# Rework of the Vector engine's per-head top-16 ranking: step pairing, scratch layout and order of the place-marking work

A Trainium2 kernel in raw Bass, reviewed for correctness before it was run.

## The reference

~~~python
import math
import jax, jax.numpy as jnp
from jax import lax
import numpy as np
D_MODEL = 1024
BATCH = 1
SEQ = 512
DEPTH = 2
N_MIXERS = 2
N_CONV = (DEPTH + 1) // 2
N_ATTN = DEPTH // 2
CONV_WIDTH = 31
N_HEADS = 16
HEAD_DIM = D_MODEL // N_HEADS
BLOCK_Q = 128
PEER_HEADS = 8
PEER_DQ = 256
PEER_DQH = PEER_DQ // 2
N_KEYS = 128
N_EXPERTS = N_KEYS * N_KEYS
PEER_TOPK = 16
PEER_CHUNK = 128
ADA_CHUNKS = 6
EPS = 1e-6
kernel_name = 'hybrid_conv_stickbreak_peer_adaln'
def _rmsnorm(x, g):
    x32 = x.astype(jnp.float32)
    y = x32 * lax.rsqrt(jnp.mean(x32 * x32, axis=-1, keepdims=True) + EPS)
    return y.astype(x.dtype) * g
def _layernorm(x, g, b):
    x32 = x.astype(jnp.float32)
    mu = jnp.mean(x32, axis=-1, keepdims=True)
    var = jnp.mean(jnp.square(x32 - mu), axis=-1, keepdims=True)
    y = (x32 - mu) * lax.rsqrt(var + EPS)
    return y.astype(x.dtype) * g + b
def _conformer_conv(h, w_in, b_in, w_dw, b_dw, ln_g, ln_b, w_out, b_out):
    a, gate = jnp.split(h @ w_in + b_in, 2, axis=-1)
    u = a * jax.nn.sigmoid(gate)
    u = lax.conv_general_dilated(
        u, w_dw[:, None, :], window_strides=(1,),
        padding=[(CONV_WIDTH - 1, 0)],
        dimension_numbers=('NWC', 'WIO', 'NWC'),
        feature_group_count=D_MODEL) + b_dw
    u = jax.nn.silu(_layernorm(u, ln_g, ln_b))
    return u @ w_out + b_out
def _stick_breaking_attention(h, w_qkv, w_o):
    B, S, _ = h.shape
    qkv = (h @ w_qkv).reshape(B, S, 3, N_HEADS, HEAD_DIM)
    q = jnp.transpose(qkv[:, :, 0], (0, 2, 1, 3))
    k = jnp.transpose(qkv[:, :, 1], (0, 2, 1, 3))
    v = jnp.transpose(qkv[:, :, 2], (0, 2, 1, 3))
    scale = 1.0 / math.sqrt(HEAD_DIM)
    outs = []
    for blk in range(S // BLOCK_Q):
        q0 = blk * BLOCK_Q
        kend = q0 + BLOCK_Q
        qb = q[:, :, q0:kend]
        kb = k[:, :, :kend]
        vb = v[:, :, :kend]
        z = jnp.einsum('bhqd,bhkd->bhqk', qb, kb).astype(jnp.float32) * scale
        t_idx = q0 + jnp.arange(BLOCK_Q)[:, None]
        s_idx = jnp.arange(kend)[None, :]
        mask = s_idx < t_idx
        log_beta = jax.nn.log_sigmoid(z)
        log_1m = jnp.where(mask, -jax.nn.softplus(z), 0.0)
        log_w = log_beta + lax.cumsum(log_1m, axis=3, reverse=True) - log_1m
        a = jnp.where(mask, jnp.exp(log_w), 0.0).astype(vb.dtype)
        outs.append(jnp.einsum('bhqk,bhkd->bhqd', a, vb))
    o = jnp.concatenate(outs, axis=2)
    o = jnp.transpose(o, (0, 2, 1, 3)).reshape(B, S, N_HEADS * HEAD_DIM)
    return o @ w_o
def _peer(h, w_q, sub_keys, u_tab, v_tab):
    B, S, D = h.shape
    T = B * S
    hf = h.reshape(T, D)
    q = (hf @ w_q).reshape(T, PEER_HEADS, 2, PEER_DQH)
    s = jnp.einsum('thcd,hcnd->thcn', q, sub_keys).astype(jnp.float32)
    top_s, top_i = lax.top_k(s, PEER_TOPK)
    cand = (top_s[:, :, 0, :, None] + top_s[:, :, 1, None, :]).reshape(
        T, PEER_HEADS, PEER_TOPK * PEER_TOPK)
    best_s, best_c = lax.top_k(cand, PEER_TOPK)
    i1 = jnp.take_along_axis(top_i[:, :, 0], best_c // PEER_TOPK, axis=-1)
    i2 = jnp.take_along_axis(top_i[:, :, 1], best_c % PEER_TOPK, axis=-1)
    experts = i1 * N_KEYS + i2
    gates = jax.nn.softmax(best_s, axis=-1).astype(h.dtype)
    n_chunk = T // PEER_CHUNK
    hk = PEER_HEADS * PEER_TOPK
    xs = hf.reshape(n_chunk, PEER_CHUNK, D)
    es = experts.reshape(n_chunk, PEER_CHUNK, hk)
    gs = gates.reshape(n_chunk, PEER_CHUNK, hk)
    def chunk(args):
        xc, ec, gc = args
        u_sel = u_tab[ec]
        act = jax.nn.gelu(jnp.einsum('tkd,td->tk', u_sel, xc), approximate=False) * gc
        return jnp.einsum('tk,tkd->td', act, v_tab[ec])
    y = lax.map(chunk, (xs, es, gs))
    return y.reshape(B, S, D)
def setup_inputs(seed: int = 0) -> dict:
    key = jax.random.key(seed)
    ks = jax.random.split(key, 24)
    D = D_MODEL
    n = jax.random.normal
    f = jnp.float32
    inv = D ** -0.5
    return {
        'x': n(ks[0], (BATCH, SEQ, D), f),
        'c': n(ks[1], (BATCH, D), f),
        'ada_w': n(ks[2], (DEPTH, D, ADA_CHUNKS * D), f) * (0.5 * inv),
        'ada_b': n(ks[3], (DEPTH, ADA_CHUNKS * D), f) * 0.01,
        'norm_mix_g': 1.0 + 0.02 * n(ks[4], (DEPTH, D), f),
        'norm_ffn_g': 1.0 + 0.02 * n(ks[5], (DEPTH, D), f),
        'cv_w_in': n(ks[6], (N_CONV, D, 2 * D), f) * inv,
        'cv_b_in': n(ks[7], (N_CONV, 2 * D), f) * 0.01,
        'cv_w_dw': n(ks[8], (N_CONV, CONV_WIDTH, D), f) * CONV_WIDTH ** -0.5,
        'cv_b_dw': n(ks[9], (N_CONV, D), f) * 0.01,
        'cv_ln_g': 1.0 + 0.02 * n(ks[10], (N_CONV, D), f),
        'cv_ln_b': n(ks[11], (N_CONV, D), f) * 0.01,
        'cv_w_out': n(ks[12], (N_CONV, D, D), f) * inv,
        'cv_b_out': n(ks[13], (N_CONV, D), f) * 0.01,
        'sb_w_qkv': n(ks[14], (N_ATTN, D, 3 * N_HEADS * HEAD_DIM), f) * inv,
        'sb_w_o': n(ks[15], (N_ATTN, N_HEADS * HEAD_DIM, D), f) * (N_HEADS * HEAD_DIM) ** -0.5,
        'pk_w_q': n(ks[16], (DEPTH, D, PEER_HEADS * PEER_DQ), f) * inv,
        'pk_keys': n(ks[17], (DEPTH, PEER_HEADS, 2, N_KEYS, PEER_DQH), f) * PEER_DQH ** -0.5,
        'pk_u': n(ks[18], (DEPTH, N_EXPERTS, D), f) * inv,
        'pk_v': n(ks[19], (DEPTH, N_EXPERTS, D), f),
        'final_g': 1.0 + 0.02 * n(ks[20], (D,), f),
    }
def reference(x, c, ada_w, ada_b, norm_mix_g, norm_ffn_g, cv_w_in, cv_b_in, cv_w_dw,
              cv_b_dw, cv_ln_g, cv_ln_b, cv_w_out, cv_b_out, sb_w_qkv, sb_w_o,
              pk_w_q, pk_keys, pk_u, pk_v, final_g):
    c_act = jax.nn.silu(c)
    for i in range(DEPTH):
        mod = (c_act @ ada_w[i] + ada_b[i])[:, None, :]
        sh1, sc1, g1, sh2, sc2, g2 = jnp.split(mod, ADA_CHUNKS, axis=-1)
        h = _rmsnorm(x, norm_mix_g[i]) * (1.0 + sc1) + sh1
        j = i // N_MIXERS
        if i % N_MIXERS == 0:
            m = _conformer_conv(h, cv_w_in[j], cv_b_in[j], cv_w_dw[j], cv_b_dw[j],
                                cv_ln_g[j], cv_ln_b[j], cv_w_out[j], cv_b_out[j])
        else:
            m = _stick_breaking_attention(h, sb_w_qkv[j], sb_w_o[j])
        x = x + g1 * m
        h = _rmsnorm(x, norm_ffn_g[i]) * (1.0 + sc2) + sh2
        x = x + g2 * _peer(h, pk_w_q[i], pk_keys[i], pk_u[i], pk_v[i])
    return _rmsnorm(x, final_g)
_drawn_inputs = setup_inputs
def setup_inputs(seed=0):
    import zlib
    import numpy as np
    out = dict(_drawn_inputs(seed))
    spreads = {}
    factors = {'norm_mix_g': 2.736,
     'cv_b_in': 4.221,
     'cv_b_dw': 3.205,
     'cv_ln_g': 2.922,
     'cv_ln_b': 4.126,
     'cv_b_out': 3.014,
     'final_g': 2.939}
    for name, (base, spread) in spreads.items():
        noise = np.random.default_rng([zlib.crc32(name.encode()), seed]).standard_normal(out[name].shape)
        drawn = base * np.exp(spread * noise) if base else spread * noise
        out[name] = __import__('jax').numpy.asarray(drawn.astype(out[name].dtype))
    for name, factor in factors.items():
        out[name] = (out[name] * factor).astype(out[name].dtype)
    return out
~~~

## The kernel before

This version passed the check below.

Parts that the change does not touch are left out, as marked.

~~~python
from contextlib import ExitStack, contextmanager
import concourse.bass as bass
from concourse import mybir
F32 = mybir.dt.float32
I32 = mybir.dt.int32
U32 = mybir.dt.uint32
U16 = mybir.dt.uint16
BF16 = mybir.dt.bfloat16
ALU = mybir.AluOpType
ACT = mybir.ActivationFunctionType
AX = mybir.AxisListType
P = 128
D = 1024
SEQ = 512
DEPTH = 2
KB = D // P
TILES = SEQ // P
HALF = 2 * P
WIDTH = 31
HEADS = 16
HD = D // HEADS
PAIRS = HEADS // 2
PH = 8
NK = 128
TOPK = 16
PICKS = PH * TOPK
MANY, FEW = 4, 4
CAND = MANY * TOPK + (TOPK - MANY) * FEW
assert (MANY + 1) * (FEW + 1) > TOPK
EPS = 1e-6
LOWEST = -3.0e38
NC = 256
CHUNK = KB * NC
UR = 8
VR = 4
BATCH = 8
BATCHES = PICKS // BATCH
ROUNDS = 2
ROUND = NK // ROUNDS
GROUP = 8
GROUPS = HALF // GROUP
SPARE = 2
QUAD = 4
PER_BATCH = NK // (2 * BATCHES)
COLS = {}
# ... lines 46 to 49 left out
    _at += _n
N_COLS = _at
ADA_CHUNKS = 6 * D // NC
STRIP = 32
STRIPS = P // STRIP
NOW = 8
QKV = [kind * 4 + j for j in range(4) for kind in range(3)]
BEGIN = [8, 0, 4] + QKV[3:]
AMID = (4, 8)
REST = [_i for _i in QKV if _i not in AMID]
FIRST = 6
CHAIN = ([("glu", 0, h, i) for h in range(2) for i in range(8)] +
         [(c, 0, h, i) for c, h, k in (("out", 0, range(4)), ("pk", 0, range(FIRST)), ("out", 1, range(4)),
                                       ("pk", 0, range(FIRST, 8)), ("pk", 1, range(8))) for i in k] +
         [(c, 1, h, i) for c, h, k in (("qkv", 0, BEGIN), ("out", 0, range(4)), ("qkv", 1, AMID), ("pk", 0, range(FIRST)),
                                       ("qkv", 1, REST), ("pk", 0, (FIRST,)), ("out", 1, range(4)),
                                       ("pk", 0, range(FIRST + 1, 8)), ("pk", 1, range(8))) for i in k])
NUMBER = {_c: _n for _n, _c in enumerate(CHAIN)}
LATE, SPARES = 6, 6
BESIDE = ({("glu", 0, 0, _i): [(0, _n) for _n in range(NOW + max(2 * _i - 2, 0), NOW + max(2 * _i, 1))] for _i in range(1, 8)} |
          {("glu", 0, 1, _i): [(0, ADA_CHUNKS - 2 + _i)] for _i in range(2)} |
          {("out", 0, 0, _i): [(1, _i)] for _i in range(3)} | {("out", 0, 0, 3): [(1, 3), (1, 4)]} |
          {("pk", 0, 0, _i): [(1, 5 + _i)] for _i in range(FIRST)} | {("pk", 0, 0, 6): [(1, 11)]})
AHEAD_AT = NUMBER["qkv", 1, 0, BEGIN[0]]
DURING = 64
BEFORE, WITHIN = 3, 4
assert DURING % BATCH == 0 and DURING == PICKS // 2 and PICKS - DURING == (BEFORE + WITHIN + 1) * BATCH
ADA = [_a for _c in CHAIN for _a in BESIDE.get(_c, ())]
OF_ADA = {_a: _n for _n, _a in enumerate(ADA)}
SH1, SC1, G1, SH2, SC2, G2 = range(0, ADA_CHUNKS, D // NC)
class Steps:
    def __init__(self, engine, sem, met):
        self.engine, self.sem, self.met, self.count, self.static = engine, sem, met, 0, 0
    def apart(self):
        self.engine.sem_inc(self.met, 1)
    def __call__(self, instruction):
        instruction.then_inc(self.sem, 1)
        self.count = self.count + 1
        self.static += 1
        self.engine.wait_ge(self.sem, self.count)
    def behind(self, instruction):
        instruction.then_inc(self.sem, 1)
        self.engine.wait_ge(self.sem, self.count)
        self.count = self.count + 1
        self.static += 1
    def free(self, instruction):
        instruction.then_inc(self.sem, 1)
        self.count = self.count + 1
        self.static += 1
    def settle(self):
        self.engine.wait_ge(self.sem, self.count)
    @contextmanager
    def loop(self, times, per, start=0):
        base, static = self.count, self.static
        with self.engine.Fori(start, start + times) as i:
            self.count = i * per + (base - start * per)
            yield i
            assert self.static - static == per, (self.static - static, per)
        self.count, self.static = base + times * per, static + times * per
assert GROUP * ROUND <= 512 and BATCHES % 2 == 0 and SPARE * QUAD == GROUP and QUAD * ROUND == HALF
def build(nc, a, out):
    with ExitStack() as ctx:
        def sb(name, shape, dt=F32):
            return ctx.enter_context(nc.sbuf_tensor(name, shape, dt))
        def ps(name):
            return ctx.enter_context(nc.psum_tensor(name, [P, 512], F32))
        def sem(name):
            return ctx.enter_context(nc.semaphore(name))
        x = sb("x", [P, TILES, D])
        mod_rows = sb("mod_rows", [P, 3 * D])
        g1_row = mod_rows[:, 0:D]
        g2_row = sb("g2_row", [P, D])
        u_rows = sb("u_rows", [P, UR, D])
        v_rows = sb("v_rows", [P, VR, D])
        weights = sb("weights", [P, 2, CHUNK])
        h_rows = sb("h_rows", [P, 2, D])
        h_t = sb("h_t", [P, KB, HALF])
        scratch = sb("scratch", [P, 3 * D])
        region = sb("region", [P, (SPARE + ROUND) * HALF])
        cols = sb("cols", [P, N_COLS])
        mod_cols = sb("mod_cols", [P, 4, KB])
        c_act = sb("c_act", [P, KB])
        c_pad = sb("c_pad", [P, KB, 2 * STRIP - 1])
        ada_rows = sb("ada_rows", [P, NC])
        ada_bias = sb("ada_bias", [ADA_CHUNKS, NC])
        ident = sb("ident", [P, P])
        strips = sb("strips", [P, STRIP])
        ones_mean = sb("ones_mean", [P, P])
        keep_past = sb("keep_past", [P, P])
        not_past = sb("not_past", [P, P])
        zero_row, ones_row = keep_past[0:1, :], not_past[0:1, :]
# ... lines 141 to 145 left out
        pick_idx = sb("pick_idx", [P, 2, PICKS])
        pick_gate = sb("pick_gate", [P, 2, 2, PICKS])
        pick_key = sb("pick_key", [P, 2, 2, PICKS])
        idx_now = sb("idx_now", [P, 2, 2, BATCH], I32)
        dots_acts = sb("dots_acts", [P, 4 * PICKS])
        dots, acts = dots_acts[:, 0:PICKS], dots_acts[:, PICKS:2 * PICKS]
        iota_places = dots_acts[:, :].bitcast(BF16).rearrange("p (k n) -> p k n", k=TOPK)
        top = sb("top", [P, 2, 2, TOPK])
        top_i = sb("top_i", [P, 3, 2, 2, TOPK], U32)
        top_f = sb("top_f", [P, 2, 2, TOPK])
        best_i = sb("best_i", [P, 2, TOPK], U16)
        sixteenth, quarter, low_bits = (sb(n, [P, 2, TOPK], U16) for n in ("sixteenth", "quarter", "low_bits"))
        place_i = sb("place_i", [P, 2, 2, TOPK], U16)
        best_of = sb("best_of", [P, 2, 2, TOPK])
        pre_idx = sb("pre_idx", [P, 2, TOPK])
        gate_max = sb("gate_max", [P, 2, 2, PH])
        gate_sum = sb("gate_sum", [P, 2, 2, PH])
# ... lines 163 to 193 left out
        PAST = WIDTH - 1
        LONG = PAST + SEQ
# ... lines 196 to 200 left out
        final_row = h_rows[:, 0, :]
        rank_room = [region[:, 10240:12288], u_rows[:, 2:4, :].rearrange("p r n -> p (r n)")]
        chosen_of = [r[:, 1024:1536].bitcast(BF16).rearrange("p (k n) -> p k n", k=TOPK) for r in rank_room]
        gates_0 = region[:, SPARE * HALF:].rearrange("p (i t) -> p i t", t=HALF)
        gates_1 = region[:, 0:ROUND * HALF].rearrange("p (q i r) -> p q i r", i=ROUND, r=QUAD)
# ... lines 206 to 209 left out
        UNITS = 2 * HEADS
        AFTER = FIRST
        PROJECTED = ((0, 1), (2,), (3, 4), (5,), (6, 7), (8,), (), ())
# ... lines 213 to 218 left out
        mean_part, var_part = out_e[1][:, HALF:2 * HALF], out_e[2][:, HALF:2 * HALF]
        def col(name, i=None, n=1):
            at, size = COLS[name]
            return cols[:, at:at + size] if i is None else cols[:, i + at:i + at + n]
# ... lines 223 to 265 left out
        LAST = (2, 3, 0, 1)
        CREDIT = 2
        U_CREDIT, V_CREDIT = BATCH, BATCH
        def full(stage, l, h, i):
            return NUMBER[stage, l, h, i] + 1
        def free(stage, l, h, i):
            return CREDIT + NUMBER[stage, l, h, i] + 1
        def half_no(l, h):
# ... lines 274 to 276 left out
        BEGUN = norm_no(1, 0, 0, 0) // 2
# ... lines 278 to 286 left out
        N_NORMS = 4 * 2 * DEPTH
        PK = {(l, h): half_no(l, h) * 8 for l in range(DEPTH) for h in range(2)}
        quarters = [slice(0, KB // 2), slice(KB // 2, KB)]
        block = ctx.enter_context(nc.Block())
        EIGHTH = 8
        ITERS = GROUPS // EIGHTH
        OWN = GROUPS - ITERS
# ... lines 294 to 302 left out
        def _(sp):
# ... lines 304 to 326 left out
            def tables(l):
# ... lines 328 to 332 left out
                for s in range(2):
                    if l == 0:
                        sp.wait_ge(late_used, LATE - 1 + s)
                    else:
                        sp.wait_ge(acc_full, len(CHAIN) - 1 + (len(CHAIN) + s) % 2)
                    u_in_(s, s)
                    v_in_(s, s)
# ... lines 340 to 396 left out
        def _(pool):
# ... lines 398 to 466 left out
            def number_places(l):
                if l:
                    pool.wait_ge(v_used, 2 * l * PICKS + V_CREDIT)
                nc.gpsimd.iota(iota_places, pattern=[[1, TOPK], [0, 4 * TOPK]], base=0, channel_multiplier=0,
                               allow_small_or_imprecise_dtypes=True).then_inc(iota_ready, 1)
            def look_up(l, h, head):
                number = PK[l, h] + head
                tt_op, ts_op, copy = nc.gpsimd.tensor_tensor, nc.gpsimd.tensor_scalar, nc.gpsimd.tensor_copy
                chosen = chosen_of[h]
                here = slice(head * TOPK, (head + 1) * TOPK)
                pool.wait_ge(found, number + 1)
                steps(copy(top_f[:, :, :, :], top_i[:, number % 3]))
                for tc in range(4):
# ... lines 480 to 492 left out
                last.then_inc(looked_up, 1)
                pool.wait_ge(looked_up, number + 1)
            def mask_past(pair):
                for e in range(2):
# ... lines 497 to 544 left out
        def _(pe):
# ... lines 546 to 550 left out
            def chunk_in(stage, l, h, i):
# ... lines 552 to 554 left out
                return weights[:, n % 2, :], acc[m % 2]
            def by_token(stage, l, h, i, lhs, bias=None):
                w, to = chunk_in(stage, l, h, i)
                if bias is not None:
# ... lines 559 to 572 left out
            def pair_norm(h):
                for tt in range(2):
# ... lines 575 to 577 left out
                    for g in range(2):
# ... lines 579 to 582 left out
                        last.then_inc(xn_t_full, 1)
            def norm(l, h, which, between=None):
                for tt in range(2):
                    n = norm_no(l, h, which, tt)
# ... lines 587 to 604 left out
            def normed_columns(l, h, which):
                pe.wait_ge(h_t_ready, norm_no(l, h, which, 1) + 1)
            def ada_chunk(n, chunk, to, first):
                window = STRIP - 1 - n
                for k in range(KB):
# ... lines 610 to 630 left out
            def spread_rows(l, halves, banks):
                if l:
                    pe.wait_ge(*((x_gather, l) if halves[0] else (x_dense, 2 * l)))
                for i in halves:
                    if i >= len(banks):
                        pe.wait_ge(rows_ready, 4 * l + i - len(banks) + 1)
                    for c in range(2):
                        row = (G1, G2)[i // 2] + i % 2 * 2 + c
# ... lines 639 to 658 left out
            def strips_summed(h, to, full, n):
                pe.wait_ge(part_ready, 2 * h + n + 1)
                nc.tensor.matmul(to, strips[:, 0:1].to_broadcast([P, P]), ln_rstd, start=True, stop=True).then_inc(full, 1)
            def mean_sum(h):
                strips_summed(h, mean, mean_full, 0)
            def variance_sum(h):
                strips_summed(h, var, var_full, 1)
            def conv_out(h, i):
# ... lines 667 to 674 left out
                by_token("out", 0, h, i, lhs, b_out_row)
            def score(l, h, i, bank=None):
                n = i + PK[l, h]
                to = mid[i % 2] if bank is None else bank
                pe.wait_ge(acc_free, free("pk", l, h, i))
                pe.wait_ge(scores_ready, n + 1)
                for tt in range(2):
# ... lines 682 to 722 left out
            def first_attention():
                def logits(pair):
                    if pair % 2 == 0:
                        pe.wait_ge(acc_free, free("qkv", 1, 0, 4 + pair // 2))
                    if pair:
                        pe.wait_ge(sigs_ready, 4 * pair)
# ... lines 729 to 745 left out
                def pair_out(pair):
                    if pair % 2 == 0:
                        pe.wait_ge(acc_free, free("qkv", 1, 0, 8 + pair // 2))
                    pe.wait_ge(a_t_ready, 4 * pair + 4)
                    if pair >= 2:
# ... lines 751 to 769 left out
            def second_attention():
                pe.wait_ge(acc_free, free("qkv", 1, 1, QKV[-1]))
                def logits(pair):
                    if pair:
# ... lines 774 to 805 left out
                for pair in range(PAIRS):
# ... lines 807 to 810 left out
                    else:
                        pe.wait_ge(acc_free, free("pk", 1, 0, FIRST))
                    weights_t(pair)
                pair_out(PAIRS - 1)
# ... lines 815 to 985 left out
        def _(act):
# ... lines 987 to 990 left out
            def roots(h, t):
                for tt in range(2):
                    steps(nc.scalar.activation(xn[:, :], x[:, t + tt, :], ACT.Square, accum_out=sumsq[:, h, tt:tt + 1]))
                nc.scalar.activation(root[:, h, :], sumsq[:, h, :], ACT.Sqrt, scale=1.0 / D, bias=eps_col[:, :]).then_inc(root_ready, 1)
            def scaled(h, tt, rows):
                nc.scalar.activation(rows, x[:, 2 * h + tt, :], ACT.Copy, scale=rstd[:, h, tt:tt + 1]).then_inc(xn_ready, 1)
            def squares(l, h, which):
                if which:
                    act.wait_ge(acc_free, free("out", l, h, 3))
                elif l == 0:
                    act.wait_ge(x_in[h], 16)
# ... lines 1002 to 1022 left out
            def pair_norm(h):
# ... lines 1024 to 1026 left out
                for tt in range(2):
                    take_pair(h, tt)
            def norm(l, h, which, between=None, query=None, scores_of=None):
                act.wait_ge(mod_ready, 3 if l else 1 + which)
                act.wait_ge(rstd_ready, root_no(l, h, which) + 1)
# ... lines 1032 to 1150 left out
            def take_q(l, h, i):
                act.wait_ge(acc_full, full("pk", l, h, i))
                nc.scalar.activation(qs[:, i % 2, :], acc[NUMBER["pk", l, h, i] % 2][:, :], ACT.Copy).then_inc(acc_free, 1)
            def take_scores(l, h, i, bank=None):
                act.wait_ge(scores_full, PK[l, h] + i + 1)
                nc.scalar.activation(scores[h][:, :, i * (2 * NK):(i + 1) * (2 * NK)],
# ... lines 1157 to 1176 left out
            def exps(l, h):
                for tt in range(2):
                    j = 2 * half_no(l, h) + tt
                    act.wait_ge(best_ready, j + 1)
                    nc.scalar.activation(pick_gate[:, h, tt, :], pick_gate[:, h, tt, :], ACT.Exp).then_inc(exp_ready, 1)
            def row_gelu(q, b):
                act.wait_ge(dots_ready, b + (q * BATCHES + 1))
# ... lines 1184 to 1319 left out
        def _(dve):
            steps = Steps(dve, dve_steps, dve_waits_met)
            tt_op, ts_op = nc.vector.tensor_tensor, nc.vector.tensor_scalar
            stt_op = nc.vector.scalar_tensor_tensor
            dve.wait_ge(consts_ready, 1)
# ... lines 1325 to 1331 left out
            def begin_columns():
                n = norm_no(1, 0, 0, 0)
                for g in range(2):
                    dve.wait_ge(xn_t_full, 2 * n + g + 1)
                    for j in range(4):
                        k = 4 * g + j
                        last = ts_op(h_t[:, k, 0:P], pair_banks[0][g][:, j * P:(j + 1) * P], mod_cols[:, 1, k:k + 1],
                                     mod_cols[:, 0, k:k + 1], ALU.mult, ALU.add)
                last.then_inc(h_t_ready, 1)
            def spread_columns(part):
                dve.wait_ge(cols_full, part + 1)
                columns = (mid[0], mid[1], acc[1])[part][:, 0:2 * ADA_CHUNKS].rearrange("p (c m k) -> p m k c", c=2, m=6)
                norms = ((0, 0, "g_mix"), (2, 3, "g_ffn"))[part:part + 1] or ((0, 0, "g_mix"), (2, 3, "g_ffn"))
                for to, m, _ in norms:
                    for r in range(2):
                        steps(nc.vector.tensor_copy(mod_cols[:, to + r, :].rearrange("p (k c) -> p k c", c=2), columns[:, m + r]))
                for to, _, g in norms:
                    last = stt_op(out=mod_cols[:, to + 1, :], in0=mod_cols[:, to + 1, :], scalar=1.0,
                                  in1=col(g, part // 2 * KB, KB), op0=ALU.add, op1=ALU.mult)
                last.then_inc(mod_ready, 1)
            def residual(l, h, i):
                m = NUMBER["out", l, h, i]
                dve.wait_ge(acc_full, full("out", l, h, i))
                dve.wait_ge(acc_free, free("out", l, h, i) - 1)
                at = slice(i * NC, (i + 1) * NC)
                both = y_tmp[:, :].rearrange("p (t n) -> p t n", t=2)
                steps(tt_op(both, acc[m % 2][:, :].rearrange("p (t n) -> p t n", t=2),
                            g1_row[:, at].unsqueeze(1).to_broadcast([P, 2, NC]), ALU.mult))
                to = x[:, 2 * h:2 * h + 2, at]
                tt_op(to, to, both, ALU.add).then_inc(acc_free, 1)
                dve.wait_ge(acc_free, free("out", l, h, i))
            def conv(h, i, taps):
                if taps[0] == 0:
                    for k in (2 * i, 2 * i + 1):
                        dve.wait_ge(acc_free, free("glu", 0, h, k))
                    now = u_t[:, 2 * i:2 * i + 2, PAST + h * HALF:PAST + (h + 1) * HALF]
                    steps(tt_op(now, now, c_ts[h][:, 2 * i:2 * i + 2, :], ALU.mult))
                for j in taps:
                    for k in (2 * i, 2 * i + 1):
# ... lines 1371 to 1373 left out
                        if j == 0:
                            steps.behind(ts_op(to, seen, tap, col("b_dw", k), ALU.mult, ALU.add))
                        else:
                            steps.behind(stt_op(out=to, in0=seen, scalar=tap, in1=to, op0=ALU.mult, op1=ALU.add))
                steps.settle()
                if taps[-1] == WIDTH - 1:
                    dve.sem_inc(conv_ready, 1)
            wide = [P, KB // 2, HALF]
            def centre(h):
                dve.wait_ge(mean_full, h + 1)
                for blocks in quarters:
                    tt_op(c_ts[h][:, blocks, :], c_ts[h][:, blocks, :], mean.unsqueeze(1).to_broadcast(wide), ALU.subtract
                          ).then_inc(centred, 1)
            def normalise(h):
                dve.wait_ge(dev_ready, h + 1)
                steps(nc.vector.reciprocal(ln_rstd, ln_rstd))
                for blocks in quarters:
                    tt_op(c_ts[h][:, blocks, :], c_ts[h][:, blocks, :], ln_rstd.unsqueeze(1).to_broadcast(wide), ALU.mult
                          ).then_inc(normed, 1)
            def attention(h, between=None):
                def head_weights(head, par, e):
                    keys = [(2 * h + tt + 1) * P for tt in range(2)]
                    stay, beta = (stay_of[par], beta_of[par]) if h else (near_stay[par], near_beta[par])
                    for tt, n in enumerate(keys):
                        if h:
                            dve.wait_ge(masked, head * 2 + (tt + 1))
                            continue
                        dve.wait_ge(sigs_ready, head * 2 + (tt + 1))
                        own = slice(n - P, n)
                        steps.behind(tt_op(stay[:, e, tt, own], stay[:, e, tt, own], not_past[:, :], ALU.max))
                        steps.behind(tt_op(beta[:, e, tt, own], beta[:, e, tt, own], keep_past[:, :], ALU.mult))
                    for tt, n in enumerate(keys):
                        steps.behind(nc.vector.tensor_tensor_scan(
                            out=stay[:, e, tt, 0:n][:, ::-1], data0=stay[:, e, tt, 0:n][:, ::-1], data1=stay[:, e, tt, 0:n][:, ::-1],
                            initial=1.0, op0=ALU.mult, op1=ALU.bypass))
                    for tt, n in enumerate(keys):
                        if tt:
                            steps.settle()
                        tt_op(beta[:, e, tt, 0:n - 1], beta[:, e, tt, 0:n - 1], stay[:, e, tt, 1:n], ALU.mult).then_inc(a_ready, 1)
                with steps.loop(PAIRS // 2, 8 if h else 24) as i:
                    for par in range(2):
                        for e in range(2):
                            head_weights(i * 4 + (2 * par + e), par, e)
                            if between:
                                between(i, 2 * par + e)
            def split_places():
                steps.behind(ts_op(sixteenth[:, :, :], best_i[:, :, :], 4, None, ALU.logical_shift_right))
                steps.behind(ts_op(quarter[:, :, :], best_i[:, :, :], 2, None, ALU.logical_shift_right))
                steps.behind(ts_op(low_bits[:, :, :], best_i[:, :, :], float(MANY * TOPK), float(TOPK - FEW), ALU.is_lt, ALU.mult))
            def join_places():
                steps.behind(stt_op(out=place_i[:, :, 0, :], in0=quarter[:, :, :], scalar=float(MANY - MANY * TOPK // FEW),
                                    in1=sixteenth[:, :, :], op0=ALU.add, op1=ALU.max))
                steps.behind(stt_op(out=place_i[:, :, 1, :], in0=low_bits[:, :, :], scalar=FEW - 1, in1=best_i[:, :, :],
                                    op0=ALU.bitwise_or, op1=ALU.bitwise_and))
            def choose(h, number):
                if number:
                    dve.wait_ge(looked_up, number)
                if number % (2 * PH) == 0:
                    dve.wait_ge(iota_ready, number // (2 * PH) + 1)
                steps.behind(tt_op(chosen_of[h], place_i[:, :, :, :].rearrange("p t c i -> p (t c i)").unsqueeze(1)
                                   .to_broadcast([P, TOPK, 4 * TOPK]), iota_places, ALU.is_equal))
            def rank(l, h, head, between=None, marked=False):
                mark = None if marked or not head else 0 if head == PH - 1 else 1
                number = PK[l, h] + head
                now_i = top_i[:, number % 3]
                rest, sums = ([rank_room[h][:, (2 * i + tt) * NK:(2 * i + tt + 1) * NK] for tt in range(2)] for i in range(2))
                cand = [r[:, 0:CAND] for r in sums]
                max_, max_index, replace = nc.vector.max, nc.vector.max_index, nc.vector.match_replace
                eights = [slice(head * TOPK + 8 * i, head * TOPK + 8 * i + 8) for i in range(2)]
                def both_apart(step, *at):
                    for tt in range(2):
                        steps.apart()
                        steps.behind(step(tt, *at))
                def list_(tt, c):
                    at = head * (2 * NK) + c * NK
                    return scores[h][:, tt, at:at + NK]
                def sums_of(rows, n, at):
                    both_sums = rank_room[h][:, 2 * NK:4 * NK].rearrange("p (t n) -> p t n", t=2)[:, :, at:at + len(rows) * n]
                    steps.behind(tt_op(both_sums.rearrange("p t (i k) -> p t i k", k=n),
                                       top[:, :, 0, rows[0]:rows[-1] + 1].unsqueeze(3).to_broadcast([P, 2, len(rows), n]),
                                       top[:, :, 1, 0:n].unsqueeze(2).to_broadcast([P, 2, len(rows), n]), ALU.add))
                dve.wait_ge(scores_ready, number + 1 + CREDIT)
                for c in range(2):
                    both_apart(lambda tt: max_(top[:, tt, c, 0:8], list_(tt, c)))
                    if c == mark:
                        split_places()
                    both_apart(lambda tt: max_index(now_i[:, tt, c, 0:8], top[:, tt, c, 0:8], list_(tt, c)))
                    if c == mark:
                        join_places()
                    both_apart(lambda tt: replace(out=rest[tt], in_to_replace=top[:, tt, c, 0:8],
                                                  in_values=list_(tt, c), imm_value=LOWEST))
                    if c == 0 == mark:
                        choose(h, number - 1)
                    both_apart(lambda tt: max_(top[:, tt, c, 8:16], rest[tt]))
                    if c == 1:
                        steps.settle()
                        sums_of(range(MANY), TOPK, 0)
                        sums_of(range(MANY, TOPK), FEW, MANY * TOPK)
                        if mark:
                            choose(h, number - 1)
                    both_apart(lambda tt: max_index(now_i[:, tt, c, 8:16], top[:, tt, c, 8:16], rest[tt]))
                    if c == mark:
                        dve.sem_inc(found, 1)
                    if c == 0 and between:
                        steps.settle()
                        between()
                left = [r[:, 0:CAND] for r in rest]
                both_apart(lambda tt: max_(pick_gate[:, h, tt, eights[0]], cand[tt]))
                both_apart(lambda tt: max_index(best_i[:, tt, 0:8], pick_gate[:, h, tt, eights[0]], cand[tt]))
                both_apart(lambda tt: replace(out=left[tt], in_to_replace=pick_gate[:, h, tt, eights[0]], in_values=cand[tt],
                                              imm_value=LOWEST))
                both_apart(lambda tt: max_(pick_gate[:, h, tt, eights[1]], left[tt]))
                both_apart(lambda tt: max_index(best_i[:, tt, 8:16], pick_gate[:, h, tt, eights[1]], left[tt]))
            def mark_places(l, h, head):
                steps.settle()
                split_places()
                steps.settle()
                join_places()
                steps.settle()
                choose(h, PK[l, h] + head)
                steps.settle()
                dve.sem_inc(found, 1)
            def less_best(l, h):
                mark_places(l, h, PH - 1)
                for tt in range(2):
                    gates = pick_gate[:, h, tt, :].rearrange("p (h k) -> p h k", h=PH)
                    steps(nc.vector.tensor_copy(gate_max[:, h, tt, :].unsqueeze(2), gates[:, :, 0:1]))
                    tt_op(gates, gates, gate_max[:, h, tt, :].unsqueeze(2).to_broadcast([P, PH, TOPK]), ALU.subtract
                          ).then_inc(best_ready, 1)
            def softmax(l, h):
                for tt in range(2):
                    gates = pick_gate[:, h, tt, :].rearrange("p (h k) -> p h k", h=PH)
                    dve.wait_ge(exp_ready, 2 * half_no(l, h) + tt + 1)
                    steps(nc.vector.tensor_reduce(gate_sum[:, h, tt, :], gates, axis=AX.X, op=ALU.add))
                    steps(nc.vector.reciprocal(gate_inv[:, h, tt, :], gate_sum[:, h, tt, :]))
                    tt_op(gates, gates, gate_inv[:, h, tt, :].unsqueeze(2).to_broadcast([P, PH, TOPK]), ALU.mult
                          ).then_inc(picks_ready, 1)
            def u_dot(q, b, r):
                dve.wait_ge(u_in[r], (b + q * BATCHES) * 16 + 16)
                stt_op(out=u_rows[:, r, :], in0=u_rows[:, r, :], scalar=1.0, in1=h_rows[:, q % 2, :], op0=ALU.mult, op1=ALU.mult,
                       accum_out=dots[:, bass.ds(b * BATCH + r, 1)]).then_inc(u_used, 1)
            def dots_done(q, b):
                dve.wait_ge(u_used, (b + q * BATCHES) * BATCH + (BATCH + U_CREDIT))
                dve.sem_inc(dots_ready, 1)
            def weigh(q, b):
                dve.wait_ge(gelu_ready, b + (q * BATCHES + 1))
                at = bass.ds(b * BATCH, BATCH)
                tt_op(acts[:, at], acts[:, at], pick_gate[:, 1, q % 2, at], ALU.mult).then_inc(acts_ready, 1)
                dve.wait_ge(acts_ready, b + (q * BATCHES + 1))
            def v_add(q, b, r):
                n = (b + q * BATCHES) * BATCH + r
                dve.wait_ge(v_in[r % VR], (b + q * BATCHES) * (16 * BATCH // VR) + 16 * (r // VR + 1))
                dve.wait_ge(v_used, n + V_CREDIT)
                y = y_of[q % 2]
                stt_op(out=y, in0=v_rows[:, r % VR, :], scalar=acts[:, bass.ds(b * BATCH + r, 1)], in1=y,
                       op0=ALU.mult, op1=ALU.add).then_inc(v_used, 1)
            def add_gather(g, c):
                half = slice(c * 512, (c + 1) * 512)
                steps(tt_op(y_tmp[:, :], y_of[g][:, half], g2_row[:, half], ALU.mult))
                steps(tt_op(x[:, 2 + g, half], x[:, 2 + g, half], y_tmp[:, :], ALU.add))
            def peer(l):
                dve.wait_ge(picks_t_ready, l + 1)
                def hots(i, s):
# ... lines 1537 to 1539 left out
                    full = [P, GROUP, NK]
                    steps.free(tt_op(hot1[:, s, :, :], iota_keys[:, ROUND:2 * ROUND].unsqueeze(1).to_broadcast(wide),
                                     pick_t[:, 0, tokens].unsqueeze(2).to_broadcast(wide), ALU.is_equal))
                    steps.behind(tt_op(hot2[:, s, :, :], iota_keys[:, :].unsqueeze(1).to_broadcast(full),
                                       pick_t[:, 1, tokens].unsqueeze(2).to_broadcast(full), ALU.is_equal))
                    tt_op(hot1[:, s, :, :], hot1[:, s, :, :], pick_t[:, 2, tokens].unsqueeze(2).to_broadcast(wide), ALU.mult
                          ).then_inc(hots_ready, 1)
                def first_hots(m):
# ... lines 1548 to 1551 left out
                    wide, full, half = [P, GROUP, ROUND], [P, GROUP, NK], [P, GROUP // 2, ROUND]
                    tt_op(hot1[:, s, :, :], iota_keys[:, 0:ROUND].unsqueeze(1).to_broadcast(wide),
                          turned_picks[0][:, tokens].unsqueeze(2).to_broadcast(wide), ALU.is_equal).then_inc(hots_marked, 1)
                    tt_op(hot2[:, s, :, :], iota_keys[:, :].unsqueeze(1).to_broadcast(full),
                          turned_picks[1][:, tokens].unsqueeze(2).to_broadcast(full), ALU.is_equal)
                    dve.wait_ge(hots_marked, l * OWN + m + 1)
                    mine = hot1[:, s, 0:GROUP // 2, :]
                    tt_op(mine, mine, turned_picks[2][:, own].unsqueeze(2).to_broadcast(half), ALU.mult).then_inc(hots_ready, 1)
                dve.wait_ge(h_rows_ready, 2 * l + 2)
                for j in range(BATCH):
# ... lines 1562 to 1567 left out
                for g in range(ROUNDS):
# ... lines 1569 to 1571 left out
                    steps(nc.vector.memset(y_of[g], 0.0))
                    if not g:
                        dve.wait_ge(gates_ready, (l * ROUNDS + g + 1) * GROUPS + CREDIT)
                    def four(b, after, between=None, half=None):
                        if half is None:
                            weigh(q, b)
                        elif half[1] == 0:
                            weigh(q, half[0])
                        for n in range(PER_BATCH):
# ... lines 1581 to 1583 left out
                            else:
                                gate = gates_1[:, :, bass.ds(b * PER_BATCH + n, 1), :]
                                e_now = e_now.rearrange("p (q r) -> p q r", r=QUAD).unsqueeze(2)
                            dve.wait_ge(e_gelu_ready, b * PER_BATCH + (dense_no(l, g) + n + 1))
                            tt_op(e_now, e_now, gate, ALU.mult).then_inc(e_act_ready, 1)
                            if g == 0 and n % 2 == 0:
                                hots(b, n // 2)
                            if between and n == 1:
                                between()
                            for r in range(n * BATCH // PER_BATCH, (n + 1) * BATCH // PER_BATCH):
                                if after:
                                    u_dot(*after, r)
                                if half is None:
                                    v_add(q, b, r)
                                elif r % 2:
# ... lines 1599 to 1627 left out
            def add_dense(l, tt):
# ... lines 1629 to 1635 left out
                dve.sem_inc(x_dense, 1)
            def late_rows(b, rows=range(BATCH)):
                if rows[0] == 0:
                    weigh(1, b)
# ... lines 1640 to 1647 left out
            steps(nc.vector.memset(c_pad[:, :, :], 0.0))
            nc.vector.tensor_copy(c_pad[:, :, STRIP - 1:STRIP], c_act[:, :].unsqueeze(2)).then_inc(c_pad_ready, 1)
            nc.vector.tensor_reduce(strips[:, :], ident[:, :].rearrange("p (j m) -> p m j", j=STRIPS), axis=AX.X, op=ALU.add
                                    ).then_inc(strips_ready, 1)
# ... lines 1652 to 1742 left out
def kernel(**inputs):
# ... lines 1744 to 1770 left out
    for name, array in arrays.items():
        array = np.ascontiguousarray(array)
        feeds[f"in_{name}"] = array
        aps[name] = nc.dram_tensor(f"in_{name}", array.shape, mybir.dt.from_np(array.dtype), kind="ExternalInput").ap()
    out = nc.dram_tensor("out", (SEQ, D), F32, kind="ExternalOutput").ap()
# ... lines 1776 to 1779 left out
~~~

## The change

The ranking of one PEER head handles two token tiles and two key lists, four independent chains. The change runs all four chains through each stage together. A new `Steps.pair` issues both tiles' instructions behind a single wait that leaves the previous pair in flight. Each list gets its own `rest` buffer and the candidate sums move to a fresh span of `rank_room`. The previous head's place marking is spread between the stages at the same points for every head.

~~~diff
--- before.py
+++ after.py
@@ -91,8 +91,15 @@
         instruction.then_inc(self.sem, 1)
         self.engine.wait_ge(self.sem, self.count)
         self.count = self.count + 1
         self.static += 1
+    def pair(self, first, second):
+        self.engine.wait_ge(self.sem, self.count - 2)
+        self.apart()
+        for instruction in (first, second):
+            instruction().then_inc(self.sem, 1)
+        self.count = self.count + 2
+        self.static += 2
     def free(self, instruction):
         instruction.then_inc(self.sem, 1)
         self.count = self.count + 1
         self.static += 1
@@ -1429,60 +1436,60 @@
                 if number:
                     dve.wait_ge(looked_up, number)
                 if number % (2 * PH) == 0:
                     dve.wait_ge(iota_ready, number // (2 * PH) + 1)
-                steps.behind(tt_op(chosen_of[h], place_i[:, :, :, :].rearrange("p t c i -> p (t c i)").unsqueeze(1)
+                steps.free(tt_op(chosen_of[h], place_i[:, :, :, :].rearrange("p t c i -> p (t c i)").unsqueeze(1)
                                    .to_broadcast([P, TOPK, 4 * TOPK]), iota_places, ALU.is_equal))
             def rank(l, h, head, between=None, marked=False):
-                mark = None if marked or not head else 0 if head == PH - 1 else 1
+                mark = head and not marked
                 number = PK[l, h] + head
                 now_i = top_i[:, number % 3]
-                rest, sums = ([rank_room[h][:, (2 * i + tt) * NK:(2 * i + tt + 1) * NK] for tt in range(2)] for i in range(2))
-                cand = [r[:, 0:CAND] for r in sums]
+                rest = [[rank_room[h][:, (2 * c + tt) * NK:(2 * c + tt + 1) * NK] for c in range(2)] for tt in range(2)]
+                both_sums = rank_room[h][:, 4 * NK:6 * NK].rearrange("p (t n) -> p t n", t=2)
+                cand = [both_sums[:, tt, 0:CAND] for tt in range(2)]
+                left = [rest[tt][0][:, 0:CAND] for tt in range(2)]
                 max_, max_index, replace = nc.vector.max, nc.vector.max_index, nc.vector.match_replace
                 eights = [slice(head * TOPK + 8 * i, head * TOPK + 8 * i + 8) for i in range(2)]
-                def both_apart(step, *at):
+                def tiles(step, *at):
+                    steps.pair(lambda: step(0, *at), lambda: step(1, *at))
+                def both_apart(step):
                     for tt in range(2):
                         steps.apart()
-                        steps.behind(step(tt, *at))
+                        steps.behind(step(tt))
+                def lists(step):
+                    for c in range(2):
+                        tiles(step, c)
                 def list_(tt, c):
                     at = head * (2 * NK) + c * NK
                     return scores[h][:, tt, at:at + NK]
                 def sums_of(rows, n, at):
-                    both_sums = rank_room[h][:, 2 * NK:4 * NK].rearrange("p (t n) -> p t n", t=2)[:, :, at:at + len(rows) * n]
-                    steps.behind(tt_op(both_sums.rearrange("p t (i k) -> p t i k", k=n),
-                                       top[:, :, 0, rows[0]:rows[-1] + 1].unsqueeze(3).to_broadcast([P, 2, len(rows), n]),
-                                       top[:, :, 1, 0:n].unsqueeze(2).to_broadcast([P, 2, len(rows), n]), ALU.add))
+                    steps.free(tt_op(both_sums[:, :, at:at + len(rows) * n].rearrange("p t (i k) -> p t i k", k=n),
+                                     top[:, :, 0, rows[0]:rows[-1] + 1].unsqueeze(3).to_broadcast([P, 2, len(rows), n]),
+                                     top[:, :, 1, 0:n].unsqueeze(2).to_broadcast([P, 2, len(rows), n]), ALU.add))
                 dve.wait_ge(scores_ready, number + 1 + CREDIT)
-                for c in range(2):
-                    both_apart(lambda tt: max_(top[:, tt, c, 0:8], list_(tt, c)))
-                    if c == mark:
-                        split_places()
-                    both_apart(lambda tt: max_index(now_i[:, tt, c, 0:8], top[:, tt, c, 0:8], list_(tt, c)))
-                    if c == mark:
-                        join_places()
-                    both_apart(lambda tt: replace(out=rest[tt], in_to_replace=top[:, tt, c, 0:8],
-                                                  in_values=list_(tt, c), imm_value=LOWEST))
-                    if c == 0 == mark:
-                        choose(h, number - 1)
-                    both_apart(lambda tt: max_(top[:, tt, c, 8:16], rest[tt]))
-                    if c == 1:
-                        steps.settle()
-                        sums_of(range(MANY), TOPK, 0)
-                        sums_of(range(MANY, TOPK), FEW, MANY * TOPK)
-                        if mark:
-                            choose(h, number - 1)
-                    both_apart(lambda tt: max_index(now_i[:, tt, c, 8:16], top[:, tt, c, 8:16], rest[tt]))
-                    if c == mark:
-                        dve.sem_inc(found, 1)
-                    if c == 0 and between:
-                        steps.settle()
-                        between()
-                left = [r[:, 0:CAND] for r in rest]
+                lists(lambda tt, c: max_(top[:, tt, c, 0:8], list_(tt, c)))
+                if mark:
+                    split_places()
+                lists(lambda tt, c: max_index(now_i[:, tt, c, 0:8], top[:, tt, c, 0:8], list_(tt, c)))
+                if mark:
+                    join_places()
+                lists(lambda tt, c: replace(out=rest[tt][c], in_to_replace=top[:, tt, c, 0:8], in_values=list_(tt, c),
+                                            imm_value=LOWEST))
+                if mark:
+                    choose(h, number - 1)
+                lists(lambda tt, c: max_(top[:, tt, c, 8:16], rest[tt][c]))
+                if mark:
+                    dve.sem_inc(found, 1)
+                if between:
+                    steps.settle()
+                    between()
+                steps.settle()
+                sums_of(range(MANY), TOPK, 0)
+                sums_of(range(MANY, TOPK), FEW, MANY * TOPK)
+                lists(lambda tt, c: max_index(now_i[:, tt, c, 8:16], top[:, tt, c, 8:16], rest[tt][c]))
                 both_apart(lambda tt: max_(pick_gate[:, h, tt, eights[0]], cand[tt]))
                 both_apart(lambda tt: max_index(best_i[:, tt, 0:8], pick_gate[:, h, tt, eights[0]], cand[tt]))
-                both_apart(lambda tt: replace(out=left[tt], in_to_replace=pick_gate[:, h, tt, eights[0]], in_values=cand[tt],
-                                              imm_value=LOWEST))
+                both_apart(lambda tt: replace(out=left[tt], in_to_replace=pick_gate[:, h, tt, eights[0]], in_values=cand[tt], imm_value=LOWEST))
                 both_apart(lambda tt: max_(pick_gate[:, h, tt, eights[1]], left[tt]))
                 both_apart(lambda tt: max_index(best_i[:, tt, 8:16], pick_gate[:, h, tt, eights[1]], left[tt]))
             def mark_places(l, h, head):
                 steps.settle()
~~~

## The check

The check is the build for the chip, then a run in the instruction-level simulator with its race detector on. The run must end, and the outputs must be finite and agree with the reference within bounds. The ways it can end:

A. it passes
B. a data race: two accesses to the same memory (SBUF, PSUM or DRAM) that nothing orders, a PSUM bank conflict among them
C. a semaphore race: a wait that different increments can meet, or an increment or clear that is not ordered with a wait and can change what the wait sees
D. deadlock or hang: instructions wait on each other for ever, whether the build finds the cycle, the simulator stops, or the run times out
E. NaN or inf turns up in an output or on the way
F. wrong values: finite, but they differ from the reference by more than the check allows
G. a read of memory that was never written or still holds another tile's data, or an access out of bounds
H. the build refuses the kernel: no space, an operand or instruction that the hardware rules do not allow, or a check of the builder such as low-precision accumulation
I. the chip stops the program with an error

## The review, before the run

**What `pair` guarantees.** With `count` = c it waits for c-2, then issues c+1 and c+2. Both may rely only on steps up to c-2. `behind` issues first and waits afterwards, so its instruction relies on the wait before it. The Trainium skill's VectorE page says the engine's DRAIN does not make a same-engine read-after-write safe, so every such dependency here needs a counted wait.

**Trace with marking.** Let E be the count on entry. The last writers of `best_i` are E-1 and E.
- First maxima: c=0 waits E-2 and is E+1, E+2. c=1 waits E and is E+3, E+4.
- `split_places` is E+5..E+7. Its first read of `best_i` needs E, which the c=1 pair already waited for.
- `max_index`: c=0 is E+8, E+9 and c=1 is E+10, E+11. All four maxima are done, since the last `behind` waited E+6.
- `join_places` is E+12, E+13. `low_bits` is E+7, and the c=1 `max_index` pair waited for exactly E+7.
- `replace`: c=0 is E+14, E+15. c=1 waits E+13 and is E+16, E+17.
- `choose`, now `free`, is E+18. It reads `place_i` from E+12 and E+13, covered by that E+13 wait.
- Second maxima: c=0 waits E+16, so `rest[tt][0]` is ready. c=1 waits E+18, so `rest[tt][1]` and `choose` are done.
- `dve.sem_inc(found, 1)` follows that E+18 wait, so Pool cannot read `chosen` early.

**Trace without marking.** Each `lists` stage adds four steps, and each pair waits for the same list's previous pair. For example the c=0 second maxima wait E+10, and the c=0 replaces are E+9 and E+10.

**Tail.** Let F be the count at `settle`.
- The sums are F+1, F+2. The c=0 `max_index` waits F and the c=1 pair waits F+2.
- The first `max_` over `cand` is F+7, with F+2 already waited for, so the sums are visible.
- `replace` into `left` overwrites `rest[tt][0]` at F+11. Its readers F+3 and F+4 are done.
- The remaining `both_apart` stages keep the old distance of two.

**Overlapping pairs.** Pairs in flight together touch different `[tt, c, 0:8]` or `[tt, c, 8:16]` slices of `top` and `now_i`, and different `rest` buffers.

**Scratch.** `rest` takes floats 0:512 of `rank_room[h]`, `both_sums` takes 512:768 and `chosen_of` starts at 1024. `CAND` is 112, inside each 128-wide half. For h=1 the new span stays in row 2 of `u_rows`, the row the old `rest` and `sums` used.

**Cross-engine counts.**
- `found` still rises once per head.
- The step count per rank is unchanged: 32, plus 6 when marking. No `loop` assertion can move.
- `top_i` slot N%3 is rewritten only after an earlier `choose` waited for `looked_up` ≥ N-2, which covers lookup N-3.
- `mark_places` settles after `choose`, so `free` is harmless there.

**Deadlock.** `between` now runs after a `choose` that waits for lookup N-2. That lookup needs only the `found` raised in rank N-1, before this `between`. The `iota_ready` wait for layer 1 depends on layer 0's late rows. These must precede half 1's `qkv` `AMID` chunks, which `CHAIN` places before the first layer-1 `pk` scores.

**Values.** The lists, candidate order, `left` and tie handling are the same operations on the same data. Lambdas are called inside `pair` immediately, with `c` passed as an argument. Each `rest` is written in full before it is read, as is `cand`.

**Least trust.** `rank_room[h][:, 4 * NK:6 * NK]` was unused by the visible ranking code, but both rooms are carved from shared buffers. Pool's lookup body is not shown. Both `rest` lists now stay live across `between()`. The room looks reserved as a whole, because `chosen` already persists in it across ranks.

Chances: A 0.80, B 0.07, C 0.02, D 0.03, E 0.01, F 0.04, G 0.01, H 0.015, I 0.005.

Forecast: A.

## The result

The version passed the check. It also gave the right result on a Trainium2 chip.

## Why

The version passed the check, so every dependency below held in that run. The reasons come from counting `steps` against the waits. No run with a part left out is shown, so each slip named here is not run.

**The central rule.** `pair` opens with `self.engine.wait_ge(self.sem, self.count - 2)`. Two earlier steps may still be in flight, and both new instructions rely only on what came before them. This is sound because `lists` alternates c=0 and c=1. Each list's previous stage lies at least one whole pair back, and the pair in between touches other slices.

With E the count on entry and no marking, the c=0 replaces are E+9 and E+10. The c=0 second maxima wait for E+10. Issuing only one list per stage through `pair` would have removed that distance.

**The tail keeps `both_apart`.** After `settle` at F, the first maxima over `cand` are F+7 and F+8. The `max_index` into `best_i` at F+9 reads what F+7 wrote. `behind` has waited for F+7 by then. A `tiles` call there would have waited only for F+6, leaving tile 1's read, F+10 of what F+8 wrote, unordered.

**`best_i` to `split_places`.** The last two writes of `best_i` are E-1 and E. The c=1 first maxima are issued at count E+2 and wait for exactly E. Placing `split_places` before those maxima would have left tile 1's places uncovered.

**`low_bits` to `join_places`.** The third split step is E+7. The c=1 `max_index` pair waits for exactly E+7 before `join_places` begins.

**`choose` as a `free` step.** It is E+18 and reads `place_i` from E+12 and E+13. The c=1 replace pair waited for E+13. The c=1 second maxima wait for exactly E+18, and only then comes `dve.sem_inc(found, 1)`. Raising `found` before those maxima would have let Pool read a half-written `chosen`.

**The sums as `free` steps.** They are F+1 and F+2. `steps.settle()` puts all four second maxima before them. The c=1 `max_index` pair waits for F+2, ahead of the first read of `cand` at F+7.

**Scratch.** `rest` now has an entry per list and fills floats 0 to 512 of `rank_room[h]`. The old span of the sums, `2 * NK:4 * NK`, is now `rest[tt][1]`. Those values are still read by the late `max_index` after the sums are issued. Leaving the sums there would have corrupted that read. The new span, 512 to 768, ends before `chosen_of` at 1024.

**Counts.** A rank still makes 32 steps, and 6 more when marking: 20 + 10 + 2 and 3 + 2 + 1. `found` still rises once per marked head. `apart` falls from 30 to 20 increments of `met` per rank. No wait on `met` appears in the code shown, and the run ended, so none was starved.

**The moved wait.** The `choose` for the first head of layer 1 is issued on the Vector engine in the second head's `rank`, if that rank marks. It waits for `iota_ready`, now ahead of that rank's `between()`. On Pool, `number_places` raises it only after `v_used` reaches 2 * 128 + 8 = 264, which needs all of layer 0's `v_add` work. Had `between()` there carried any of that work, the engines would have waited on each other for ever. The run ended, so, if that rank marks, it does not.

**Not settled.** The evidence does not show the bodies passed as `between`, Pool's full lookup, or why `apart` is needed. It also does not show how much time the new order saves.

## On a chip

This version was also run on a Trainium2 chip and gave the right result, so the question is closed for that run. In general a simulator pass is not proof of what the chip does. One correct chip run does not show the margin under other timing.

## The review in hindsight

The forecast was right. The deciding step was the numbered trace. It found that the tightest edges meet their waits exactly: E for `best_i`, E+7 for `low_bits`, E+18 for `choose` and F+2 for the sums. The review also checked that the new sums span clears both `rest` and `chosen_of`.

There is one real gap. "The step count per rank is unchanged" covers `steps`, but the review never counted the other semaphore that `pair` touches. `apart` is now called once per pair, so `met` rises 20 times per rank and not 30. A wait on an absolute value of `met` sized for the old count could have hung. The visible code has none, and the review should have said so.

The deadlock paragraph found the right danger, the earlier `iota_ready` wait. Its closure, "These must precede half 1's `qkv` `AMID` chunks", is an inference about lines that are left out. The run supports its conclusion but not that particular reasoning.

## What to carry to other kernels

When a change relaxes per-step waits to keep several instructions in flight, number the steps and compare each reader's wait with its writer's number, especially where the two are equal. Check that every stage still has enough independent chains to fill the gap, and keep the tighter form where it has not. When chains begin to overlap, give each its own scratch and recheck what the old addresses now hold. Recount every semaphore the helper touches, and any cross-engine wait that moved past a callback.
